# A change to a kernel

A Trainium2 kernel in raw Bass. Each change is traced through the code before it is run; then its result is given, and at the end why.

## The inputs

From the reference program:

~~~python
D_MODEL = 1024
BATCH = 1
SEQ = 1024
DEPTH = 1
DEC_BATCH = 8
DEC_SEQ = 8
PAST_LEN = 2048
PAGE_SIZE = 128
HEAD_DIM = 64
H_DIFF = 4
H_SB = 8
DIFF_W = H_DIFF * 2 * HEAD_DIM
SB_W = H_SB * HEAD_DIM
MIX_W = DIFF_W + SB_W
N_BUCKETS = 32
MAX_DISTANCE = 128
N_GROUPS = 4
EXPERTS_PER_GROUP = 4
TOP_K_INNER = 2
D_EXPERT = 256
Q_BLOCK = 128
NORM_EPS = 1e-6
SUBLN_EPS = 1e-5
kernel_name = 'hymba_diffattn_stickbreak_hmoe_step'
_drawn_inputs = setup_inputs
def setup_inputs(seed: int = 0) -> dict:
    key = jax.random.key(seed)
    ks = jax.random.split(key, 24)
    n_pages = PAST_LEN // PAGE_SIZE
    n_pool = (DEC_BATCH * n_pages * 5) // 4
    nrm = lambda k, s, sc: jax.random.normal(k, s, jnp.float32) * sc
    page_table = jax.random.permutation(ks[0], n_pool)[:DEC_BATCH * n_pages].reshape(DEC_BATCH, n_pages).astype(jnp.int32)
    return {
        'x_prompt': nrm(ks[1], (BATCH, SEQ, D_MODEL), 1.0),
        'x_sample': nrm(ks[2], (DEC_BATCH, DEC_SEQ, D_MODEL), 1.0),
        'cache_kv_diff': nrm(ks[3], (n_pool, PAGE_SIZE, DEPTH, 2, H_DIFF, 2 * HEAD_DIM), 1.0),
        'cache_kv_sb': nrm(ks[4], (n_pool, PAGE_SIZE, DEPTH, 2, H_SB, HEAD_DIM), 1.0),
        'page_table': page_table,
        'rel_bias': nrm(ks[5], (N_BUCKETS, H_DIFF), 0.5),
        'g_mix': 1.0 + nrm(ks[6], (DEPTH, D_MODEL), 0.02),
        'w_in': nrm(ks[7], (DEPTH, D_MODEL, 3 * MIX_W), D_MODEL ** -0.5),
        'lambda_q1': nrm(ks[8], (DEPTH, HEAD_DIM), 0.1),
        'lambda_k1': nrm(ks[9], (DEPTH, HEAD_DIM), 0.1),
        'lambda_q2': nrm(ks[10], (DEPTH, HEAD_DIM), 0.1),
        'lambda_k2': nrm(ks[11], (DEPTH, HEAD_DIM), 0.1),
        'subln_g': 1.0 + nrm(ks[12], (DEPTH, 2 * HEAD_DIM), 0.02),
        'w_out': nrm(ks[13], (DEPTH, MIX_W, D_MODEL), MIX_W ** -0.5),
        'g_ffn': 1.0 + nrm(ks[14], (DEPTH, D_MODEL), 0.02),
        'w_group': nrm(ks[15], (DEPTH, D_MODEL, N_GROUPS), D_MODEL ** -0.5),
        'b_group': nrm(ks[16], (DEPTH, N_GROUPS), 0.01),
        'w_erouter': nrm(ks[17], (DEPTH, D_MODEL, N_GROUPS, EXPERTS_PER_GROUP), D_MODEL ** -0.5),
        'b_erouter': nrm(ks[18], (DEPTH, N_GROUPS, EXPERTS_PER_GROUP), 0.01),
        'w_gate': nrm(ks[19], (DEPTH, N_GROUPS, EXPERTS_PER_GROUP, D_MODEL, D_EXPERT), D_MODEL ** -0.5),
        'w_up': nrm(ks[20], (DEPTH, N_GROUPS, EXPERTS_PER_GROUP, D_MODEL, D_EXPERT), D_MODEL ** -0.5),
        'w_down': nrm(ks[21], (DEPTH, N_GROUPS, EXPERTS_PER_GROUP, D_EXPERT, D_MODEL), D_EXPERT ** -0.5),
        'g_final': 1.0 + nrm(ks[22], (D_MODEL,), 0.02),
    }
def setup_inputs(seed=0):
    import zlib
    import numpy as np
    out = dict(_drawn_inputs(seed))
    spreads = {}
    factors = {'lambda_k1': 6.469,
     'lambda_q2': 6.595,
     'subln_g': 10.841,
     'b_group': 19.628,
     'b_erouter': 27.828,
     'g_final': 7.972,
     'g_ffn': 3.515}
    for name, (base, spread) in spreads.items():
        noise = np.random.default_rng([zlib.crc32(name.encode()), seed]).standard_normal(out[name].shape)
        drawn = base * np.exp(spread * noise) if base else spread * noise
        out[name] = __import__('jax').numpy.asarray(drawn.astype(out[name].dtype))
    for name, factor in factors.items():
        out[name] = (out[name] * factor).astype(out[name].dtype)
    return out
~~~

## The kernel

This version passes the check below. Parts that the changes do not touch are left out, as marked.

~~~python
import math
from contextlib import ExitStack
import numpy as np
import concourse.bass as bass
from concourse import mybir
from concourse.alu_op_type import AluOpType as ALU
ACT = mybir.ActivationFunctionType
AX = mybir.AxisListType
F32 = mybir.dt.float32
I32 = mybir.dt.int32
F32R = mybir.dt.float32r
D_MODEL = 1024
SEQ = 1024
DEC_BATCH, DEC_SEQ = 8, 8
PAST_LEN, PAGE = 2048, 128
N_PAGES = PAST_LEN // PAGE
HEAD = 64
H_DIFF, H_SB = 4, 8
HALF_W = H_DIFF * 2 * HEAD
# ... lines 20 to 27 left out
P = 128
KC = D_MODEL // P
N_SAMPLE = DEC_BATCH * DEC_SEQ
PT = SEQ // P
TILES = PT + 1
BANK = 512
BLOCKS = MIX_W // P
# ... lines 35 to 42 left out
MOE_TILES = (TOP_K * (SEQ + N_SAMPLE) + N_EXPERTS * (P - 1)) // P
class Count:
    def __init__(self, sem, per):
        self.sem, self.per = sem, per
    def after(self, turn, k):
        assert -self.per <= k < self.per
        return turn * self.per + (self.per + k + 1)
def constants(nc, ctx, t):
    t.ident = ctx.enter_context(nc.sbuf_tensor("ident", [P, P], F32))
# ... lines 52 to 66 left out
    before, t.held = t.held, ExitStack()
# ... lines 68 to 72 left out
ROLE_NAMES = ("k", "q", "v")
ROLE_COLS = {"q": 0, "k": 1, "v": 2}
GROUPS = [(kind, role) for kind in range(2) for role in ROLE_NAMES]
# ... lines 76 to 78 left out
PJ_BANKS = 3
def project_steps():
    out = []
    for g, (_, role) in enumerate(GROUPS):
# ... lines 83 to 87 left out
def project(nc, t):
    with ExitStack() as ctx:
        sems = []
        def sb(name, shape, dt=F32):
            return ctx.enter_context(nc.sbuf_tensor(name, shape, dt))
        def ps(name, shape):
            return ctx.enter_context(nc.psum_tensor(name, shape, F32))
        def sem(name):
            sems.append(t.held.enter_context(nc.semaphore(name)))
            return sems[-1]
        steps = project_steps()
        number = {step: n for n, step in enumerate(steps)}
        in_rows = {step: n for n, step in enumerate(s for s in steps if GROUPS[s[0]][1] != "q" or s[2] == BY_ROWS)}
        in_cols = {step: n for n, step in enumerate(s for s in steps if s not in in_rows)}
# ... lines 102 to 107 stand in the diff
        w_first = [sb(f"w_in_split0_{n}", [P, KC, BANK], F32R) for n in range(2)]
        by_distance = sb("bias_by_distance", [P, H_DIFF + 1, DIST])
# ... lines 110 to 118 left out
        qkT = sb("qk_transposed", [P, 3, BANK])
# ... lines 120 to 123 left out
        tr_ps = ps("kT_ps", [P, 3, BANK])
# ... lines 125 to 131 left out
        diag_done, across, row_kept = sem("rstd_diagonals_done"), sem("rstd_across"), sem("rstd_by_column_kept")
# ... lines 133 to 138 stand in the diff
        folded = [s for s in in_rows if s[1] == PT]
        w_view = t.w_in.rearrange("(k p) n -> k p n", p=P)
        assert all(t.uses.place[use] == n and use[0] == "keys" for n, use in enumerate(t.uses.order[0:AHEAD_PAGES]))
        tables = Tables(nc, ctx, sems, t, [row_ps[:, n, :] for n in range(2)], by_distance)
        by_row = list(in_rows)
        def live(n):
            return P if n < PT else N_SAMPLE
# ... lines 146 to 152 left out
        with nc.Block() as block:
            @block.sync
            def _(sp):
# ... lines 156 to 180 left out
                def store_turned(step):
                    g, tile, _ = step
# ... lines 183 to 191 stand in the diff
                    c0, c1 = CHUNKS[c]
# ... lines 193 to 198 stand in the diff
                    if k in (2, 5):
# ... lines 200 to 204 left out
                for g, (kind, role) in enumerate(GROUPS):
                    if g == len(GROUPS) - 1:
                        sp.wait_ge(pj_done, last_of(g - 1))
                        sp.wait_ge(w_lo_done, len(GROUPS) * KC)
# ... lines 209 to 214 stand in the diff
                        if g == 0:
# ... lines 216 to 224 left out
                    if role != "v":
                        store_turned(of_group[g][-1])
# ... lines 227 to 232 stand in the diff
                    pool.wait_ge(means, n + 1)
# ... lines 234 to 304 left out
            def _(dve):
# ... lines 306 to 319 left out
                def keep_turned(step):
                    n, m = turned[step], staged[step]
# ... lines 322 to 329 stand in the diff
                    dve.wait_ge(pj_done, n + 1)
# ... lines 331 to 460 left out
        t.proj_stores = [(rows_stored[u], 16 * len(row_stores[u])) for u in range(3)] + \
            [(qkT_stored[u], 16 * len(range(u, len(staged), 3))) for u in range(3)]
        t.left = sems
# ... lines 464 to 470 stand in the diff
    t.sub_g = keep("sub_g", [P, 1])
    t.pages = keep("page_ids", [1, DEC_BATCH * N_PAGES], I32)
class Tables:
    def __init__(self, nc, ctx, sems, t, banks, by_distance):
        def sb(name, shape, dt=F32):
            return ctx.enter_context(nc.sbuf_tensor(name, shape, dt))
        def sem(name):
            sems.append(t.held.enter_context(nc.semaphore(name)))
            return sems[-1]
# ... lines 480 to 490 left out
        self.zeroed, self.rb_loaded, self.lam_loaded = sem("rb_zeroed"), sem("rb_loaded"), sem("lam_loaded")
# ... lines 492 to 494 left out
        self.step, self.exps = sem("lambda_step"), sem("lambda_exps_done")
# ... lines 496 to 506 left out
    def spread(self, sp):
        t = self.t
        sp.wait_ge(self.bias_kept, H_DIFF + 1)
        sp.dma_start(t.bias_dram.rearrange("h p n -> p h n"), self.by_distance[:, :, :]).then_inc(self.bias_stored, 16)
# ... lines 511 to 517 stand in the diff
            sp.dma_start(t.near_dram[head], distances(t, head, P, NEAR)).then_inc(self.bias_stored, 16)
    def loads_done(self, sp):
        sp.wait_ge(self.near_loaded, 16 * 2 * (P // DEC_SEQ))
        sp.wait_ge(self.bias_stored, 16 * (1 + H_DIFF))
        sp.wait_ge(self.pages_loaded, 16)
    def bias(self, pe, head, banks_read):
# ... lines 524 to 527 left out
        if head >= 2:
            pe.wait_ge(self.bias_kept, head - 1)
        pe.matmul(self.banks[head % 2][:, 0:DIST], self.rb_wide[:, head, :], self.buckets[:, :], start=True, stop=True)\
# ... lines 531 to 537 stand in the diff
# ... lines 538 to 544 left out
    def keep(self, dve, head):
        dve.wait_ge(self.bias_done, head + 1)
        dve.tensor_copy(self.by_distance[:, head, :], self.banks[head % 2][:, 0:DIST]).then_inc(self.bias_kept, 1)
    def rest(self, dve):
        t, step = self.t, self.step
# ... lines 550 to 560 left out
def distances(t, head, rows, cols):
    return bass.AP(t.bias_dram.tensor, head * P * DIST + P - 1, [[DIST - 1, rows], [1, cols]])
DIFF, STICK = 0, 1
# ... lines 564 to 574 stand in the diff
V_GROUPS = (D_PAGES + PER_TURN - 1) // PER_TURN
NEW = N_PAGES
S_GROUPS = N_PAGES // 2 + 1
# ... lines 578 to 610 left out
    pages = [page_at(kind, s) for s in score_group_places(kind, g)]
# ... lines 612 to 614 left out
ORDERS = {
    DIFF: {
        "PE": ("sqsqsoqosqosqqoosqtqoqotssosusaoaaaqtqoossottoaqsatqoaausosoostoqoaaotaasstosustoqoasqasooasaqaqosot"
                "fqouqstuoqsottuoaotozsosoqataqoaotaaosssaqaosqaaqqtooazsassatosoaaataotuqousqusqootfoaataaaosaooaqoq"
                "ssaqataosqtssoaaoaqaaaoaotsqstsofsuuoaaaauooaaotaaataaotaoatazzaataf"),
        "DVE": ("bsmsmmmqskmmkqmsmmmmksnkskqmkmtnkqqqqqqkkwmmtsbnsmssmmmnmtsmntstmnksmkukmmmtusmmknsmmstmnmmnmtmstsmq"
                "nskmtqsmmwmqwmqqnqssqmmumkqksrqkbsknwtmmtfsnumummsntmmmnmktkmtnsmsmtmqnmtmmsssqmnmsmqkqmqmqnqsqqtmkk"
                "stkmsskwnmnukwrkwttubmmsummnmsmmkfntmmktmsmkkmnmsmstkqknmssqmmtmnmqqqsmqrqwtqkknwqmskmswmwfstusnumum"
                "mmutnmtntnnrttfw"),
        "ACT": ("qmmmssmqsomqmsommqmosqqmwmomomqqommqowswosssumsmmmqomqomossoosqsmmomqmmmosummomosmqoommomsmommussmom"
                "sqoqsmsmswmooqmqmsmoowwsuqqmmoomuqmomoummmosomsosqommmqoommsmmssqmmsooqmqomqmmwosssosomswowuuqmommmq"
                "ummmmoomqomomoossqmqmmssqmoosmmqsmsmomoqmoowssswmoswmummuoooummqmooo"),
    },
    STICK: {
# ... lines 629 to 648 left out
        page_scores=[(it, g) for it in firsts for g in range(S_GROUPS)],
# ... lines 650 to 652 left out
        turn=[(it, g) for it in firsts for g in range(V_GROUPS)],
        apply=[(it, s) for it in firsts for s in range(D_PAGES)],
        spread=[(it,) for it in firsts],
        rows=[(it,) for it in firsts],
# ... lines 657 to 660 left out
    for engine, letters in ORDERS[kind].items():
# ... lines 662 to 667 left out
    for step in plan:
# ... lines 669 to 672 left out
        place = len(places) % PLACES
        both = name == "page_scores" and kind == DIFF and args[0] == S_GROUPS - 2 or \
# ... lines 675 to 679 left out
def page_places(nc, ctx, t, name):
    t.page_rows = ctx.enter_context(nc.sbuf_tensor(name, [P, PAGE_PLACES, PAIR, KIND_BLOCKS, P], F32))
def head_places(nc, ctx, t):
    t.head_qT = ctx.enter_context(nc.sbuf_tensor("head_qT", [P, 2, SEQ], F32))
# ... lines 684 to 692 stand in the diff
    t.v_loaded = [ctx.enter_context(nc.semaphore(f"v_loaded{u}")) for u in range(2)]
    t.near_stick_loaded = ctx.enter_context(nc.semaphore("near_stick_loaded"))
# ... lines 695 to 703 left out
        self.order, self.place, self.turn, self.next_of, self.kind_of = [], {}, {}, {}, {}
        n, held, turns = 0, {}, [0] * PAGE_PLACES
        for kind in (DIFF, STICK):
# ... lines 707 to 718 left out
        self.place[use], self.turn[use] = place, turns[place]
        if place in held:
# ... lines 721 to 736 left out
def load_page(sp, t, use):
    name, kind, it, s = use
    place = t.uses.place[use]
# ... lines 740 to 747 stand in the diff
        at = SEQ + (it * PAIR + e) * DEC_SEQ
        sp.dma_start(t.new_v[0:DEC_SEQ, turn % 2, e, :, :], (t.new_kvd, t.new_kvs)[kind][at:at + DEC_SEQ, HALF_W:2 * HALF_W])\
          .then_inc(t.new_v_loaded[turn % 2], 16)
def attention(nc, t, kind):
    with ExitStack() as ctx:
        sems = []
        def sb(name, shape, dt=F32):
            return ctx.enter_context(nc.sbuf_tensor(f"{name}_{kind}", shape, dt))
        def ps(name, shape):
            return ctx.enter_context(nc.psum_tensor(f"{name}_{kind}", shape, F32))
        def sem(name):
            sems.append(t.held.enter_context(nc.semaphore(f"{name}_{kind}")))
            return sems[-1]
        def count(name, per):
            return Count(sem(name), per)
        qT, kT, v, oT = t.head_qT, t.head_kT, t.head_v, t.head_oT
# ... lines 764 to 772 left out
        else:
            left = sb("rest_products", [P, 2, 2, SEQ + 1])
# ... lines 775 to 784 stand in the diff
        sW = sb("sample_weights", [P, KEYS])
        o_rows_s = sb("sample_o_rows", [P, 2 * P])
        sT = sb("sample_weights_T", [P, D_PAGES, P])
        sO_ps = ps("sample_o_ps", [P, 2 * P])
        chunks = score_chunks(kind)
        n_chunks = len(chunks)
        last_chunk = [max(g for g, c in enumerate(chunks) if c[0] == i) for i in range(PT)]
        n_groups = [len(turned_groups(kind, i)) for i in range(PT)]
        groups_upto = np.cumsum(n_groups).tolist()
        orders = engine_orders(kind)
# ... lines 795 to 802 left out
        def pages_here(engine, *step):
            used = pages_of_step(kind, step)
            for use in used:
                engine.wait_ge(t.page_loaded[t.uses.place[use]], 32 * t.uses.turn[use] + 32)
            first = t.uses.place[used[0]]
            rows = t.pages_ahead if used[0] in t.uses.order[0:AHEAD_PAGES] else t.page_rows
            return rows[:, first:first + len(used), :, :, :]
        def read(*step):
            return place_read[places[step]]
        def blocks_of(*step):
            return ring[places[step]][:, :, :].rearrange("p a (b n) -> p (a b) n", n=P)
# ... lines 814 to 833 left out
        w_turned = count("weights_T_in_psum", groups_upto[-1])
        o_done = count("o_in_psum", PT)
# ... lines 836 to 850 stand in the diff
            sscan = count("sample_rest_products", S_GROUPS)
        sweighed = count("sample_weights_done", 2 if kind == DIFF else V_GROUPS)
        applied = count("pages_applied", D_PAGES)
        rows_kept = count("sample_rows_kept", 1)
        heads_done = count("sample_heads_in_psum", 1)
# ... lines 856 to 861 stand in the diff
# ... lines 862 to 905 left out
                def store(it):
# ... lines 907 to 912 left out
                    sp.dma_start(t.oT[:, it + TURNS * kind, 0:SEQ], oT[:, it % 2, :]).then_inc(oT_stored[it % 2], 16)
                steps = dict(score=score, page_scores=page_scores, apply=apply, store=store)
# ... lines 915 to 925 stand in the diff
# ... lines 926 to 955 left out
            def _(pe):
                for c in (sc_done, w_turned, o_done, sT_done, ps_done, applied, heads_done):
# ... lines 958 to 963 stand in the diff
                    place_free(pe, "score", it, i, g)
                    _, k0, k1, _ = chunks[g]
                    for u in range(2):
                        last = pe.matmul(ring[places["score", it, i, g]][:, u, 0:k1 - k0], qT[half(u), it % 2, i * P:(i + 1) * P],
                                         kT[half(u), it % 2, k0:k1], start=True, stop=True)
                    last.then_inc(sc_done.sem, 1)
                def out(it, i, n):
# ... lines 971 to 983 left out
                    if kind == DIFF:
                        pe.wait_ge(o_kept.sem, o_kept.after(it, i - 1))
                    else:
# ... lines 987 to 992 stand in the diff
                                             start=(kb == 0), stop=(kb == i))
                        else:
                            for u in range(2):
                                last = pe.matmul(o_ps[half(u), 0:P], v[:, it % 2, kb, half(u)],
                                                 wT[:, u * (i + 1) + kb, :], start=(kb == 0), stop=(kb == i))
                    last.then_inc(o_done.sem, 1)
                def turn_out(it, i):
                    pe.wait_ge(o_normed.sem, o_normed.after(it, i))
                    place_free(pe, "turn_out", it, i)
# ... lines 1002 to 1029 stand in the diff
                        pe.wait_ge(sweighed.sem, sweighed.after(it, min(g, 1)))
                    else:
                        pe.wait_ge(sweighed.sem, sweighed.after(it, g))
# ... lines 1033 to 1039 left out
                def apply(it, s):
# ... lines 1041 to 1046 left out
                    if page_at(kind, s) == NEW:
                        pe.wait_ge(t.new_v_loaded[turn % 2], 32 * (turn // 2) + 32)
                        page_v = t.new_v[:, turn % 2, :, :, :]
# ... lines 1050 to 1059 stand in the diff
                    pe.wait_ge(rows_kept.sem, rows_kept.after(it, 0))
                    for b in range(KIND_BLOCKS):
                        cols = slice(16 * b, 16 * b + 16)
                        last = pe.matmul(sO_ps[:, 0:P].rearrange("p (e c) -> p e c", e=PAIR)[:, :, cols],
# ... lines 1064 to 1073 left out
            def _(dve):
# ... lines 1075 to 1143 left out
                def turn_out(it, i):
# ... lines 1145 to 1147 left out
                    dve.tensor_scalar_mul(oT[:, it % 2, i * P:(i + 1) * P], blocks_of("turn_out", it, i)[:, 0, :], t.sub_g[:, 0:1])\
# ... lines 1149 to 1171 stand in the diff
                        dve.wait_ge(ps_done.sem, ps_done.after(it, g))
                        at, n, col = (PAGE, PAGE, 0) if g == S_GROUPS - 2 else (0, DEC_SEQ, PAGE)
                        dve.wait_ge(sweighed.sem, sweighed.after(it, -1))
# ... lines 1175 to 1188 left out
                def weigh_diff(it, n):
                    if n == 0:
                        dve.wait_ge(speaks.sem, speaks.after(it, S_GROUPS - 1))
# ... lines 1192 to 1197 stand in the diff
                    if g:
# ... lines 1199 to 1202 left out
                def share(it, g):
# ... lines 1204 to 1208 left out
                    dve.tensor_tensor(sW[:, keys], sW[:, keys], s_left[:, keys.start + 1:keys.stop + 1], ALU.mult)\
                       .then_inc(sweighed.sem, 1)
                def turn(it, g):
                    if g % 2 == 1:
# ... lines 1213 to 1233 stand in the diff
                    dve.wait_ge(heads_done.sem, heads_done.after(it, 0))
                    dve.tensor_copy(t.sample_o[:, it * PAIR:(it + 1) * PAIR, HEAD * kind:HEAD * (kind + 1)],
                                    sO_ps[:, 0:P].rearrange("p (e c) -> p e c", e=PAIR)).then_inc(so_kept.sem, 1)
# ... lines 1237 to 1247 left out
            def _(act):
# ... lines 1249 to 1332 left out
                def turn(it, g):
                    if g % 2 == 0:
                        pages = group_places(kind, g)
# ... lines 1336 to 1343 stand in the diff
                for name, *args in orders["ACT"]:
                    if name in steps:
# ... lines 1346 to 1352 stand in the diff
N_SLOTS = MOE_TILES * P
# ... lines 1354 to 1359 left out
Y_BANKS = 3
O_PLACES = 2
FAR_BLOCKS = BLOCKS - 2
ROUTE_COLS = COL_TILE
def mix_out(nc, t):
    with ExitStack() as ctx:
        sems = []
        def sb(name, shape, dt=F32):
            return ctx.enter_context(nc.sbuf_tensor(name, shape, dt))
        def ps(name, shape):
            return ctx.enter_context(nc.psum_tensor(name, shape, F32))
        def sem(name):
            sems.append(t.held.enter_context(nc.semaphore(name)))
            return sems[-1]
# ... lines 1374 to 1384 left out
        rows = t.page_rows[:, :, :, :, :].rearrange("p k e b n -> p k (e b n)")
# ... lines 1386 to 1403 left out
        zeroed, spare_stored = sem("zeroed_y"), sem("spare_rows_stored")
# ... lines 1405 to 1412 left out
        step, sums, roots = sem("sample_step"), sem("sample_sums"), sem("sample_roots")
# ... lines 1414 to 1701 left out
    def keep(name, shape, dt=F32):
        return ctx.enter_context(nc.sbuf_tensor(name, shape, dt, side="right"))
    t.rank = keep("first_wins", [P, TILES, N_GROUPS])
    t.spare = keep("spare_slots", [P, TILES])
    t.before = keep("before_less_one", [P, P])
# ... lines 1707 to 1715 left out
    for dst, src in ((t.spare, t.spare_const), (t.before, t.before_const), (t.token, t.token_const),
                     (t.sums_of_parts, t.sum_map)):
# ... lines 1718 to 1720 left out
    def keep(name, shape, dt=F32):
        return ctx.enter_context(nc.sbuf_tensor(name, shape, dt))
# ... lines 1723 to 1753 left out
        sems = []
        def sb(name, shape, dt=F32):
            return ctx.enter_context(nc.sbuf_tensor(name, shape, dt))
        def sem(name):
            sems.append(t.held.enter_context(nc.semaphore(name)))
            return sems[-1]
# ... lines 1760 to 1790 left out
        part = sb("slot_parts", [P, 2, PAIRS])
        place = sb("place_hot", [P, PAIRS, P])
# ... lines 1793 to 1798 left out
        new = sb("new_expert", [1, MOE_TILES])
# ... lines 1800 to 1807 left out
        step, gexp, wexp = sem("route_step"), sem("g_exp_done"), sem("w_exp_done")
# ... lines 1809 to 1990 left out
        sems = []
        def sb(name, shape, dt=F32):
            return ctx.enter_context(nc.sbuf_tensor(name, shape, dt))
        def ps(name, shape):
            return ctx.enter_context(nc.psum_tensor(name, shape, F32))
        def sem(name):
            sems.append(t.held.enter_context(nc.semaphore(name)))
            return sems[-1]
# ... lines 1999 to 2004 left out
        w_gu, w_dn, rows, rows_loaded = t.w_gu, t.w_dn, t.slot_rows, t.rows_loaded
# ... lines 2006 to 2034 left out
        def live(n):
            return P if n < PT else N_SAMPLE
# ... lines 2037 to 2280 left out
def host_constants():
# ... lines 2282 to 2287 left out
    table[N_BUCKETS + 1, n <= 0] = NEG
# ... lines 2289 to 2295 stand in the diff
    spare[N_SAMPLE:, PT] = N_SLOTS + np.arange(N_SAMPLE, P)
    before = np.triu(np.ones((P, P), np.float32), 1) - 1
# ... lines 2298 to 2307 left out
def step_kernel(nc, t):
    def scratch(name, shape, dt=F32):
# ... lines 2310 to 2315 stand in the diff
    t.x1 = scratch("scratch_x1", (ALL + P, D_MODEL))
    t.h2 = scratch("scratch_h2", (ALL, D_MODEL))
    t.held, t.left = ExitStack(), []
    with ExitStack() as ctx:
        constants(nc, ctx, t)
        t.logits = ctx.enter_context(nc.sbuf_tensor("logits", [P, TILES, N_LOGITS], F32))
        with ExitStack() as att:
# ... lines 2323 to 2333 left out
            t.head_oT = att.enter_context(nc.sbuf_tensor("head_oT", [P, 2, SEQ], F32))
# ... lines 2335 to 2347 left out
        with ExitStack() as parts:
            t.gu_split = parts.enter_context(nc.sbuf_tensor("w_gate_up_split", [P, 2, 2, KC, GU], F32R))
# ... lines 2350 to 2352 left out
def kernel(**inputs):
# ... lines 2354 to 2357 left out
    n_pool = a["cache_kv_diff"].shape[0]
    host = host_constants()
    x_sample = a["x_sample"].reshape(N_SAMPLE, D_MODEL)
# ... lines 2361 to 2368 stand in the diff
    for name in ("w_gate", "w_up"):
        host[name] = a[name][0].reshape(N_EXPERTS, D_MODEL, D_EXPERT)
    host["w_down"] = a["w_down"][0].reshape(N_EXPERTS, D_EXPERT, D_MODEL)
    for name in ("page_table", "rel_bias", "g_final"):
        host[name] = a[name]
    for name in ("g_mix", "w_in", "lambda_q1", "lambda_k1", "lambda_q2", "lambda_k2", "subln_g", "w_out", "g_ffn",
                 "w_group", "b_group"):
        host[name] = a[name][0]
# ... lines 2377 to 2393 left out
~~~

## The check

Each version is built for the chip and then run in the instruction-level simulator with its race detector on. The run must end, and the outputs must be finite and agree with the reference within bounds. A version can fail by a data race, a semaphore race, a deadlock, NaN or inf, wrong values, a read of memory that it has not written, or a refusal by the build. The simulator fills memory that was never written with NaN and refuses most reads of bytes that still belong to an earlier tile. The race detector takes semaphore waits and drains, with what follows from them, as order. Queue order serves between TensorE's matmuls and transposes, except in the row-tile case below; on another engine it does not order a compute instruction's write after an earlier compute instruction's read, whatever the distance. It also counts as data races, when nothing orders them, two engines on one PSUM bank and 32-partition quadrant, reads included; two matmuls from different row tiles of one tiling mode into one bank and quadrant; and two Pool instructions in which different Q7 cores both read or both write the same 16 partitions, the cores being counted from each operand's start partition. A wait on an engine's compute instruction covers its earlier compute instructions. Most reads of SBUF or PSUM bytes last written under another tensor's name are refused, padding included.

## Change 1, to the kernel above

~~~diff
--- before.py
+++ after.py
@@ -102,6 +102,7 @@
         of_group = [[s for s in steps if s[0] == g] for g in range(len(GROUPS))]
         turned = {step: n for n, step in enumerate(s for s in steps if GROUPS[s[0]][1] == "k" or s[2] == BY_ROWS)}
         staged = {step: n for n, step in enumerate(s for s in steps if s in turned or s in in_cols)}
+        by_head_after = {(2, 3): (0, "k"), (3, 3): (0, "q"), (4, 3): (1, "k"), (5, 2): (1, "q")}
         row_stores = [[s for s in in_rows if in_rows[s] % 3 == u and GROUPS[s[0]][1] != "q"] for u in range(3)]
         x_T = sb("x_T_tiles", [P, XT_PLACES, KC, P])
         w_raw = sb("w_in_now", [P, KC, BANK])
@@ -133,6 +134,7 @@
         w_hi_done, w_lo_done = sem("w_in_hi_done"), sem("w_in_lo_done")
         pj_done, rows_kept, cols_kept = sem("proj_in_psum"), sem("proj_rows_kept"), sem("proj_columns_kept")
         tr_done, tr_kept = sem("kT_in_psum"), sem("kT_kept")
+        by_head_loaded = sem("sample_by_head_loaded")
         low_taken = sem("sample_low_products_taken")
         rows_stored, qkT_stored = t.rows_stored, t.qkT_stored
         low_rows = [x_T[0:N_SAMPLE, 0, :, :].rearrange("p k c -> p (k c)")[:, 0:BANK], diag[0:N_SAMPLE, 0:BANK]]
@@ -183,9 +185,13 @@
                     n = staged[step]
                     sp.wait_ge(tr_kept, turned[step] + 1)
                     kind, role = GROUPS[g]
-                    rows = P if tile < PT else N_SAMPLE
-                    sp.dma_start((t.kT if role == "k" else t.qT)[:, kind * 4:kind * 4 + 4, tile * P:tile * P + rows],
-                                 qkT[:, n % 3, 0:4 * rows].rearrange("p (b c) -> p b c", c=rows)).then_inc(qkT_stored[n % 3], 16)
+                    if tile == PT:
+                        sp.dma_start((t.sample_kT if role == "k" else t.sample_qT_rows)[:, kind * 4:kind * 4 + 4, :, :],
+                                     qkT[:, n % 3, 0:4 * N_SAMPLE].rearrange("p (b e n) -> p b e n", b=4, e=PAIR))\
+                          .then_inc(qkT_stored[n % 3], 16)
+                        return
+                    sp.dma_start((t.kT if role == "k" else t.qT)[:, kind * 4:kind * 4 + 4, tile * P:(tile + 1) * P],
+                                 qkT[:, n % 3, :].rearrange("p (b c) -> p b c", c=P)).then_inc(qkT_stored[n % 3], 16)
                 def store_columns(step):
                     g, b, c = step
                     n = staged[step]
@@ -193,6 +199,16 @@
                     sp.wait_ge(cols_kept, in_cols[step] + 1)
                     sp.dma_start(t.qT[:, GROUPS[g][0] * 4 + b, c0:c1], qkT[:, n % 3, 0:c1 - c0])\
                       .then_inc(qkT_stored[n % 3], 16)
+                def load_by_head(kind, role):
+                    stored = staged[[s for s in turned if s[1] == PT and GROUPS[s[0]] == (kind, role)][0]]
+                    sp.wait_ge(qkT_stored[stored % 3], 16 * (stored // 3) + 16)
+                    src, dst = (t.sample_kT, t.new_kT) if role == "k" else (t.sample_qT_rows, t.sample_qT)
+                    for e in range(PAIR):
+                        for u in range(2):
+                            sp.dma_start(dst[HEAD * e:HEAD * e + HEAD, kind * KIND_HEADS + u:(kind + 1) * KIND_HEADS:2, :, :]
+                                         .rearrange("p b i n -> p b (i n)"),
+                                         src[HEAD * u:HEAD * u + HEAD, kind * KIND_BLOCKS:(kind + 1) * KIND_BLOCKS, e, :])\
+                              .then_inc(by_head_loaded, 16)
                 load_xT(0)
                 for k in range(KC):
                     load_w(0, k)
@@ -209,6 +225,8 @@
                         sp.wait_ge(tables.pages_loaded, 16)
                         t.page_ids = PageIds(nc, t)
                     for n, step in enumerate(of_group[g]):
+                        if (g, n) in by_head_after:
+                            load_by_head(*by_head_after[g, n])
                         if g == len(GROUPS) - 1:
                             for use in t.uses.order[2 * n:min(2 * n + 2, AHEAD_PAGES)]:
                                 load_page(sp, t, use)
@@ -227,6 +245,7 @@
                     if g == 1:
                         tables.spread(sp)
                 tables.loads_done(sp)
+                sp.wait_ge(by_head_loaded, 16 * 4 * PAIR * 2)
             @block.gpsimd
             def _(pool):
                 for n in range(TILES):
@@ -322,8 +341,14 @@
                     dve.wait_ge(tr_done, n + 1)
                     if m >= 3:
                         dve.wait_ge(qkT_stored[m % 3], 16 * (m // 3))
-                    scale, cols = HEAD ** -0.5 if GROUPS[step[0]][1] == "q" else 1.0, 4 * live(step[1])
-                    dve.tensor_scalar_mul(qkT[:, m % 3, 0:cols], tr_ps[:, n % 3, 0:cols], scale).then_inc(tr_kept, 1)
+                    scale = HEAD ** -0.5 if GROUPS[step[0]][1] == "q" else 1.0
+                    if step[1] < PT:
+                        dve.tensor_scalar_mul(qkT[:, m % 3, :], tr_ps[:, n % 3, :], scale).then_inc(tr_kept, 1)
+                        return
+                    out = qkT[:, m % 3, 0:4 * N_SAMPLE].rearrange("p (b e i n) -> p e b i n", b=4, e=PAIR, n=DEC_SEQ)
+                    src = tr_ps[:, n % 3, 0:4 * N_SAMPLE].rearrange("p (b i e n) -> p e b i n", b=4, e=PAIR, n=DEC_SEQ)
+                    dve.tensor_scalar_mul(out[:, 0, :, :, :], src[:, 0, :, :, :], scale)
+                    dve.tensor_scalar_mul(out[:, 1, :, :, :], src[:, 1, :, :, :], scale).then_inc(tr_kept, 1)
                 def fold_rows(step):
                     n, r = number[step], in_rows[step]
                     high, low = slice(0, N_SAMPLE), slice(N_SAMPLE, 2 * N_SAMPLE)
@@ -464,7 +489,8 @@
 def table_places(nc, ctx, t):
     def keep(name, shape, dt=F32):
         return ctx.enter_context(nc.sbuf_tensor(name, shape, dt))
-    t.q_heads = keep("sample_q_by_head", [P, DEC_BATCH, BLOCKS, 2, DEC_SEQ])
+    t.sample_qT = keep("sample_q_by_head", [P, 2 * KIND_HEADS, TURNS, DEC_SEQ])
+    t.new_kT = keep("new_keys_by_head", [P, 2 * KIND_HEADS, TURNS, DEC_SEQ])
     t.near_dec = keep("near_bias_sample", [P, 2, PAGE + DEC_SEQ])
     t.neg_lambda = keep("neg_lambda", [P, 1])
     t.row_factor = keep("row_factor", [P, 1])
@@ -511,7 +537,7 @@
         sp.wait_ge(self.bias_stored, 16)
         for n in range(P // DEC_SEQ):
             rows = slice(DEC_SEQ * n, DEC_SEQ * (n + 1))
-            for kind, head in ((DIFF, n // 2 % H_DIFF), (STICK, H_DIFF)):
+            for kind, head in ((DIFF, n // PAIR // 2), (STICK, H_DIFF)):
                 sp.dma_start(t.near_dec[rows, kind, :], distances(t, head, DEC_SEQ, PAGE + DEC_SEQ))\
                   .then_inc(self.near_loaded, 16)
         for head in range(H_DIFF):
@@ -531,7 +557,6 @@
           .then_inc(self.bias_done, 1)
     def zeros(self, dve):
         dve.memset(self.rb[0:N_BUCKETS, :], 0.0).then_inc(self.zeroed, 1)
-        dve.memset(self.t.q_heads[:, :, :, :, :], 0.0).then_inc(self.zeroed, 1)
     def widen(self, dve):
         dve.wait_ge(self.rb_loaded, 48)
         dve.tensor_copy(self.rb_wide[:, :, :], self.rb[:, :].unsqueeze(2).broadcast_to([N_BUCKETS + 2, H_DIFF + 1, P]))\
@@ -564,11 +589,12 @@
 TURNS = 4
 PAIR = 2
 KIND_BLOCKS = BLOCKS // 2
+KIND_HEADS = 2 * KIND_BLOCKS
 COL_TILE = 32
 PLACES = 3
 PER_TURN = 8
 PAGE_PLACES = 20
-AHEAD_PAGES = 14
+AHEAD_PAGES = 16
 LATE_PAGES = 7
 D_PAGES = N_PAGES + 1
 KEYS = PAST_LEN + DEC_SEQ
@@ -684,9 +710,7 @@
     t.head_kT = ctx.enter_context(nc.sbuf_tensor("head_kT", [P, 2, SEQ], F32))
     t.head_v = ctx.enter_context(nc.sbuf_tensor("head_v", [P, 2, PT, P], F32))
     t.near_stick = ctx.enter_context(nc.sbuf_tensor("near_bias_stick", [P, NEAR], F32))
-    t.new_kT = ctx.enter_context(nc.sbuf_tensor("new_keys_T", [P, BLOCKS, N_SAMPLE], F32))
     t.new_v = ctx.enter_context(nc.sbuf_tensor("new_values", [P, 2, PAIR, KIND_BLOCKS, P], F32))
-    t.new_kT_loaded = ctx.enter_context(nc.semaphore("new_keys_T_loaded"))
     t.new_v_loaded = [ctx.enter_context(nc.semaphore(f"new_values_loaded{u}")) for u in range(2)]
     t.oT_stored = [ctx.enter_context(nc.semaphore(f"oT_stored{u}")) for u in range(2)]
     t.qk_loaded = [ctx.enter_context(nc.semaphore(f"qk_loaded{u}")) for u in range(2)]
@@ -740,8 +764,11 @@
     for e in range(PAIR):
         page = t.page_ids.of(name, it * PAIR + e, page_at(kind, s))
         src = ((t.cache_kT_d, t.cache_kT_s) if name == "keys" else (t.cache_v_d, t.cache_v_s))[kind]
-        sp.dma_start(t.page_rows[:, place, e, :, :], src[bass.ds(page, 1), :, :].rearrange("a k n -> (a k) n"))\
-          .then_inc(t.page_loaded[place], 16)
+        if name == "keys":
+            dst = t.page_rows[HEAD * e:HEAD * e + HEAD, place, :, :, :].rearrange("p e b n -> p (e b n)")
+        else:
+            dst = t.page_rows[:, place, e, :, :].rearrange("p b n -> p (b n)")
+        sp.dma_start(dst, src[bass.ds(page, 1), :, :].rearrange("a k n -> (a k) n")).then_inc(t.page_loaded[place], 16)
 def load_new_values(sp, t, turn):
     kind, it = turn // TURNS, turn % TURNS
     for e in range(PAIR):
@@ -775,10 +802,11 @@
             beta = sb("betas", [P, 2, 2, SEQ])
         ring = [ps(f"turns_and_scores_ps{n}", [P, 2, BANK]) for n in range(PLACES)]
         o_ps = ps("o_ps", [P, BANK])
-        q_block = sb("q_by_block", [P, PAIR, KIND_BLOCKS, COL_TILE])
+        q_block = sb("q_by_head", [P, KIND_HEADS, COL_TILE])
         if kind == DIFF:
             sS = sb("sample_scores", [P, KEYS])
-            sstat = sb("sample_stats", [P, 6])
+            sstat = sb("sample_stats", [P, 7])
+            pair_first = sb("rows_by_pair", [P, P])
             speak = sb("sample_peaks", [P, S_GROUPS])
         else:
             s_left = sb("sample_rest_products", [P, KEYS + 1])
@@ -836,15 +864,13 @@
         if kind == STICK:
             oT_kept = count("oT_kept", PT)
         sT_done = count("sample_weights_T_in_psum", V_GROUPS)
-        q_in = sb("sample_qT", [P, BLOCKS, N_SAMPLE if kind == DIFF else 1])
-        q_in_loaded = sem("sample_qT_loaded")
         zeroed = sem("constants_written")
-        q_spread = count("q_by_block_done", 2)
+        q_spread = count("q_by_head_done", 2 * PAIR)
         ps_done = count("page_scores_in_psum", S_GROUPS)
         if kind == DIFF:
             smax = count("sample_max", 1)
             speaks = count("sample_peaks_done", S_GROUPS)
-            sinv = count("sample_inverse_sums", 3)
+            sinv = count("sample_inverse_sums", 4)
         else:
             sgates = count("sample_rest_done", S_GROUPS)
             snear = count("sample_near_masked", 1)
@@ -856,6 +882,10 @@
         so_kept = count("sample_o_kept", 1)
         def half(u):
             return slice(HEAD * u, HEAD * u + HEAD)
+        def of_pair(cols, e):
+            return cols.rearrange("p m (h e q) -> p m h e q", e=PAIR, q=DEC_SEQ)[:, :, :, e, :]
+        def by_pair(cols, e):
+            return cols.rearrange("p m (e h q) -> p m h e q", e=PAIR, q=DEC_SEQ)[:, :, :, e, :]
         with nc.Block() as block:
             @block.sync
             def _(sp):
@@ -915,11 +945,9 @@
                 if kind == DIFF:
                     for stored, stores in t.proj_stores:
                         sp.wait_ge(stored, stores)
-                    sp.dma_start(q_in[:, :, :], t.qT[:, :, SEQ:SEQ + N_SAMPLE]).then_inc(q_in_loaded, 16)
                     load_head(0)
                     for use in t.uses.order[AHEAD_PAGES:PAGE_PLACES]:
                         load_page(sp, t, use)
-                    sp.dma_start(t.new_kT[:, :, :], t.kT[:, :, SEQ:SEQ + N_SAMPLE]).then_inc(t.new_kT_loaded, 16)
                     for turn in range(2):
                         load_new_values(sp, t, turn)
                     sp.dma_start(t.near_stick[:, :], distances(t, H_DIFF, P, NEAR)).then_inc(t.near_stick_loaded, 16)
@@ -958,6 +986,7 @@
                     pe.sem_inc(c.sem, c.per)
                 if kind == DIFF:
                     pe.sem_inc(oT_done.sem, oT_done.per)
+                last_out = []
                 def score(it, i, g):
                     if g == 0:
                         pe.wait_ge(t.qk_loaded[it % 2], 32 * ((it + TURNS * kind) // 2) + 32)
@@ -987,6 +1016,7 @@
                         pe.wait_ge(oT_kept.sem, oT_kept.after(it, i - 1))
                     if i == 0:
                         pe.wait_ge(t.v_loaded[it % 2], 16 * ((it + TURNS * kind) // 2) + 16)
+                    last_out.append((it, i))
                     for kb in range(i + 1):
                         if kind == DIFF:
                             last = pe.matmul(o_ps[:, 0:P], wT[:, i % 2 * 8 + kb, :], v[:, it % 2, kb, :],
@@ -1002,28 +1032,23 @@
                     pe.transpose(blocks_of("turn_out", it, i)[:, 0, :], o_norm[:, :], t.ident[:, :]).then_inc(oT_done.sem, 1)
                 def page_scores(it, g):
                     if g == 0:
-                        pe.wait_ge(q_spread.sem, q_spread.after(it, 1))
+                        pe.wait_ge(q_spread.sem, q_spread.after(it, 2 * PAIR - 1))
                     new = not pages_of_step(kind, ("page_scores", it, g))
-                    if new:
-                        pe.wait_ge(t.new_kT_loaded, 16)
-                    else:
-                        pages = pages_here(pe, "page_scores", it, g)
+                    if not new:
+                        pages = pages_here(pe, "page_scores", it, g).rearrange("p a e b n -> p a (e b) n")
                     place_free(pe, "page_scores", it, g)
                     if not new:
                         own_wait(pe, t)
                     s_ps = ring[places["page_scores", it, g]]
                     for part in range(2):
                         for c in range(P // COL_TILE):
-                            e, b = c // 2, 2 * (c % 2) + part
-                            rows = slice(COL_TILE * c, COL_TILE * (c + 1))
-                            at = (it * PAIR + e) * DEC_SEQ
+                            h, rows = 2 * c + part, slice(COL_TILE * c, COL_TILE * (c + 1))
                             if new:
-                                out = s_ps[rows, 0, 0:DEC_SEQ]
-                                keys = t.new_kT[:, KIND_BLOCKS * kind + b, at:at + DEC_SEQ]
+                                out, keys = s_ps[rows, 0, 0:DEC_SEQ], t.new_kT[:, KIND_HEADS * kind + h, it, :]
                             else:
                                 out = s_ps[rows, 0, 0:S_KEYS].rearrange("p (a k) -> p a k", k=PAGE)
-                                keys = pages[:, :, e, b, :]
-                            last = pe.matmul(out, q_block[:, e, b, :], keys, start=(part == 0), stop=(part == 1))
+                                keys = pages[:, :, h, :]
+                            last = pe.matmul(out, q_block[:, h, :], keys, start=(part == 0), stop=(part == 1))
                     last.then_inc(ps_done.sem, 1)
                 def turn(it, g):
                     if kind == DIFF:
@@ -1050,10 +1075,16 @@
                     else:
                         page_v = pages_here(pe, "apply", it, s)[:, 0, :, :, :]
                         own_wait(pe, t)
+                    if kind == DIFF and s == D_PAGES - 1:
+                        pe.wait_ge(sinv.sem, sinv.after(it, 2))
+                        pe.wait_ge(zeroed, 1 + PAIR)
+                        if last_out:
+                            pe.wait_ge(o_kept.sem, o_kept.after(*last_out[-1]))
+                        pe.matmul(o_ps[:, P:P + 1], pair_first[:, :], sstat[:, 3:4], start=True, stop=True)
                     for c in range(P // COL_TILE):
                         rows = slice(COL_TILE * c, COL_TILE * (c + 1))
-                        b = 2 * (c % 2)
-                        last = pe.matmul(sO_ps[rows, :], sT[0:n, s, rows], page_v[0:n, c // 2, b:b + 2, :],
+                        e, b = c // 2, 2 * (c % 2)
+                        last = pe.matmul(sO_ps[rows, :], sT[0:n, s, rows], page_v[0:n, e, b:b + 2, :],
                                          start=(s == 0), stop=(s == D_PAGES - 1))
                     last.then_inc(applied.sem, 1)
                 def heads(it):
@@ -1149,23 +1180,22 @@
                        .then_inc(read("turn_out", it, i), 1)
                 def spread(it):
                     if it == 0:
-                        dve.memset(q_block[:, :, :, :], 0.0).then_inc(zeroed, 1)
+                        dve.memset(q_block[:, :, :], 0.0).then_inc(zeroed, 1)
                         if kind == DIFF:
-                            dve.wait_ge(q_in_loaded, 16)
-                            for u in range(2):
-                                for s in range(DEC_BATCH):
-                                    dve.tensor_copy(t.q_heads[half(u), s, :, u, :], q_in[half(u), :, DEC_SEQ * s:DEC_SEQ * (s + 1)])\
-                                       .then_inc(zeroed, 1)
-                            dve.wait_ge(zeroed, 1 + 2 * DEC_BATCH)
+                            for e in range(PAIR):
+                                dve.tensor_copy(by_pair(pair_first[:, :].unsqueeze(1), e), of_pair(t.ident[:, :].unsqueeze(1), e))\
+                                   .then_inc(zeroed, 1)
+                            dve.wait_ge(zeroed, 1 + PAIR)
                         else:
                             dve.memset(s_left[:, KEYS:KEYS + 1], 1.0).then_inc(zeroed, 1)
                             dve.wait_ge(zeroed, 3)
                     dve.wait_ge(ps_done.sem, ps_done.after(it, -1))
-                    for odd in range(2):
-                        dve.tensor_copy(q_block[:, :, odd::2, 16 * odd:16 * odd + 16],
-                                        t.q_heads[:, it * PAIR:(it + 1) * PAIR,
-                                                  KIND_BLOCKS * kind + odd:KIND_BLOCKS * (kind + 1):2, :, :]
-                                        .rearrange("p s b u q -> p s b (u q)")).then_inc(q_spread.sem, 1)
+                    for e in range(PAIR):
+                        for u in range(2):
+                            col = 2 * DEC_SEQ * u + DEC_SEQ * e
+                            dve.tensor_copy(q_block[half(e), u::2, col:col + DEC_SEQ],
+                                            t.sample_qT[half(e), KIND_HEADS * kind + u:KIND_HEADS * (kind + 1):2, it, :])\
+                               .then_inc(q_spread.sem, 1)
                 def page_scores(it, g):
                     s_ps = ring[places["page_scores", it, g]]
                     if kind == DIFF and g >= S_GROUPS - 2:
@@ -1192,6 +1222,15 @@
                         dve.wait_ge(sinv.sem, sinv.after(it, -1))
                         dve.tensor_reduce(sstat[:, 0:1], speak[:, :], axis=AX.X, op=ALU.max, negate=True)\
                            .then_inc(smax.sem, 1)
+                    elif n == 2:
+                        dve.wait_ge(sweighed.sem, sweighed.after(it, 1))
+                        dve.wait_ge(applied.sem, applied.after(it, -1))
+                        dve.tensor_tensor(sstat[:, 5:6], sstat[:, 1:2], sstat[:, 4:5], ALU.add).then_inc(sinv.sem, 1)
+                        dve.wait_ge(sinv.sem, sinv.after(it, 0))
+                        dve.reciprocal(sstat[:, 2:3], sstat[:, 5:6]).then_inc(sinv.sem, 1)
+                        dve.wait_ge(sinv.sem, sinv.after(it, 1))
+                        dve.tensor_tensor(sstat[:, 3:4], sstat[:, 2:3], t.row_factor[:, :], ALU.mult)\
+                           .then_inc(sinv.sem, 1)
                 def weigh_stick(it, g):
                     keys = score_keys(kind, g)
                     dve.wait_ge(sgates.sem, sgates.after(it, g))
@@ -1213,21 +1252,16 @@
                         pages = group_places(kind, g)
                         dve.wait_ge(sT_done.sem, sT_done.after(it, g))
                         dve.wait_ge(applied.sem, applied.after(it, pages[-1] - D_PAGES))
-                        dve.tensor_copy(sT[:, pages[0]:pages[-1] + 1, :], blocks_of("turn", it, g)[:, 0:len(pages), :])\
-                           .then_inc(read("turn", it, g), 1)
+                        cols = blocks_of("turn", it, g)[:, 0:len(pages), :]
+                        dve.tensor_copy(by_pair(sT[:, pages[0]:pages[-1] + 1, :], 0), of_pair(cols, 0))
+                        dve.tensor_copy(by_pair(sT[:, pages[0]:pages[-1] + 1, :], 1), of_pair(cols, 1)).then_inc(read("turn", it, g), 1)
                 def rows(it):
                     dve.wait_ge(applied.sem, applied.after(it, NEW))
                     dve.wait_ge(heads_done.sem, heads_done.after(it, -1))
                     if kind == DIFF:
-                        dve.wait_ge(sweighed.sem, sweighed.after(it, 1))
-                        dve.tensor_tensor(sstat[:, 5:6], sstat[:, 1:2], sstat[:, 4:5], ALU.add).then_inc(sinv.sem, 1)
-                        dve.wait_ge(sinv.sem, sinv.after(it, 0))
-                        dve.reciprocal(sstat[:, 2:3], sstat[:, 5:6]).then_inc(sinv.sem, 1)
-                        dve.wait_ge(sinv.sem, sinv.after(it, 1))
-                        dve.tensor_tensor(sstat[:, 3:4], sstat[:, 2:3], t.row_factor[:, :], ALU.mult)\
-                           .then_inc(sinv.sem, 1)
-                        dve.wait_ge(sinv.sem, sinv.after(it, 2))
-                        dve.tensor_scalar_mul(o_rows_s[:, :], sO_ps[:, :], sstat[:, 3:4]).then_inc(rows_kept.sem, 1)
+                        dve.tensor_copy(sstat[:, 6:7], o_ps[:, P:P + 1]).then_inc(sinv.sem, 1)
+                        dve.wait_ge(sinv.sem, sinv.after(it, 3))
+                        dve.tensor_scalar_mul(o_rows_s[:, :], sO_ps[:, :], sstat[:, 6:7]).then_inc(rows_kept.sem, 1)
                     else:
                         dve.tensor_copy(o_rows_s[:, :], sO_ps[:, :]).then_inc(rows_kept.sem, 1)
                 def heads(it):
@@ -1336,8 +1370,10 @@
                         n = page_keys(page_at(kind, pages[0]))
                         act.wait_ge(sT_done.sem, sT_done.after(it, g))
                         act.wait_ge(applied.sem, applied.after(it, pages[-1] - D_PAGES))
-                        act.activation(sT[0:n, pages[0]:pages[-1] + 1, :], blocks_of("turn", it, g)[0:n, 0:len(pages), :],
-                                       ACT.Copy).then_inc(read("turn", it, g), 1)
+                        cols = blocks_of("turn", it, g)[0:n, 0:len(pages), :]
+                        act.activation(by_pair(sT[0:n, pages[0]:pages[-1] + 1, :], 0), of_pair(cols, 0), ACT.Copy)
+                        act.activation(by_pair(sT[0:n, pages[0]:pages[-1] + 1, :], 1), of_pair(cols, 1), ACT.Copy)\
+                           .then_inc(read("turn", it, g), 1)
                 steps = dict(score=score, out=out, page_scores=page_scores, turn=turn)
                 if kind == DIFF:
                     steps |= dict(soft=soft_diff, weigh=weigh_diff)
@@ -1346,7 +1382,7 @@
                         steps[name](*args)
         if kind == STICK:
             sems += t.page_loaded + t.qk_loaded + t.v_loaded + t.oT_stored + [t.near_stick_loaded]
-            sems += t.new_v_loaded + [t.new_kT_loaded]
+            sems += t.new_v_loaded
             sems += t.rows_stored + t.qkT_stored
         t.left = sems
 N_LOGITS = N_GROUPS + N_EXPERTS
@@ -2289,7 +2325,7 @@
     mask_rows = np.zeros((2, H_DIFF + 1), np.float32)
     mask_rows[0, :H_DIFF] = 1
     mask_rows[1, H_DIFF] = 1
-    half = np.arange(P) // DEC_SEQ % 2
+    half = np.arange(P) // (PAIR * DEC_SEQ) % 2
     half_map = np.stack([1 - half, half], 1).astype(np.float32)
     rank = np.tile(np.arange(N_GROUPS, 0, -1, dtype=np.float32), (TILES, 1))
     spare = np.zeros((P, TILES), np.float32)
@@ -2310,6 +2346,8 @@
         return nc.dram_tensor(name, shape, dt).ap()
     t.qT = scratch("scratch_qT", (P, BLOCKS, ALL))
     t.kT = scratch("scratch_kT", (P, BLOCKS, ALL))
+    t.sample_qT_rows = scratch("scratch_sample_qT", (P, BLOCKS, PAIR, TURNS * DEC_SEQ))
+    t.sample_kT = scratch("scratch_sample_kT", (P, BLOCKS, PAIR, TURNS * DEC_SEQ))
     t.oT = scratch("scratch_oT", (P, BLOCKS, ALL))
     t.bias_dram = scratch("scratch_bias", (H_DIFF + 1, P, DIST))
     t.near_dram = scratch("scratch_near", (H_DIFF, P, NEAR))
@@ -2361,8 +2399,8 @@
     host["x"] = np.concatenate([a["x_prompt"].reshape(SEQ, D_MODEL), x_sample, x_sample])
     host["xT"] = host["x"].reshape(TILES, P, KC, P).transpose(0, 3, 2, 1).reshape(TILES, P, KC * P)
     for name, cache in (("d", a["cache_kv_diff"]), ("s", a["cache_kv_sb"])):
-        cache = cache.reshape(n_pool, PAGE, 2, KIND_BLOCKS, P)
-        host["cache_kT_" + name] = cache[:, :, 0].transpose(0, 3, 2, 1).reshape(n_pool, P, HALF_W)
+        cache = cache.reshape(n_pool, PAGE, 2, KIND_HEADS, HEAD)
+        host["cache_kT_" + name] = cache[:, :, 0].transpose(0, 3, 2, 1).reshape(n_pool, HEAD, KIND_HEADS * PAGE)
         host["cache_v_" + name] = cache[:, :, 1].reshape(n_pool, PAGE, HALF_W)
     host["w_erouter"] = a["w_erouter"][0].reshape(D_MODEL, N_EXPERTS)
     host["b_erouter"] = a["b_erouter"][0].reshape(N_EXPERTS)
~~~

### Trace

1. The diff, hunk by hunk.
   - `project` gains `by_head_after` and semaphore `by_head_loaded`.
   - `store_turned` sends the sample tile to `sample_kT` / `sample_qT_rows`, and `load_by_head` reads them back into `t.new_kT` / `t.sample_qT`.
   - `keep_turned` writes the sample tile in pair order with two DVE instructions.
   - `q_heads`, its memset, the old `new_kT`, `new_kT_loaded` and `q_in` go.
   - `near_dec` rows and `half_map` take the order (head, e, query).
   - `AHEAD_PAGES` goes from 14 to 16. Key pages land as 64 partitions per sample.
   - `q_block` becomes [P, 8, 32], `sstat` gets a seventh column, and `pair_first` is new.
   - Counts: `q_spread` 4, `sinv` 4.
   - PE `apply` gains a wait on `sinv` and a matmul into `o_ps[:, P:P+1]`.
   - DVE `weigh_diff` gains a branch `n == 2`, moved out of `rows`.
   - DVE and ACT `turn` copy in pair order.
   - Host key caches become [pool, 64, 8*128].

2. Do the by-head loads have written sources? `load_by_head` waits `16 * (stored // 3) + 16` on the staged place's store. It issues 2*PAIR = 4 DMAs for each of 4 calls, so 16 DMAs give 256. The final wait is `16 * 4 * PAIR * 2` = 256. The DMA destination stays within 64 partitions from 0 or 64, and every later dim steps along the row. This closes.

3. Is the score row order consistent? `h = 2 * c + part`, and the column is `16u + 8e + q`, with u the parity of h. The row is therefore 32c + 16u + 8e + q = 16h + 8e + q. `n // PAIR // 2` gives h // 2 for the diff bias, and `// (PAIR * DEC_SEQ) % 2` gives h % 2 for the half map. The unused columns of `q_block` are the memset zeros, so the two `part` matmuls add correctly. Consistent.

4. Does the weight order match `apply`? `by_pair(sT, e)` takes `of_pair(cols, e)`, so sT column (e, h, q) holds row (h, e, q). Tile c then uses `e = c // 2` and blocks from `b = 2 * (c % 2)`. `pair_first` permutes the identity's columns the same way, so its matmul carries the factor into (e, h, q). Values agree. Each copy pair in `turn` increments only on its second instruction, which covers the first.

5. Is the new PSUM column safe beside `out`? The matmul waits `o_kept.after(*last_out[-1])`. `out` also uses the same `o_ps` bank, and DVE `rows` later reads column P. By the Trainium skill's PSUM page, a `start` clears written-bits, not data, so a later `out` over columns 0:P leaves the factor. Whether an `out` between the last apply and DVE's read can collide depends partly on left-out lines 971 to 983. That is left as a possibility, not a finding.

6. Now the moved DVE arithmetic. Before the change, `rows` itself made the inverse sums. Now `weigh_diff` does so at `elif n == 2`, and PE does:
   `pe.wait_ge(sinv.sem, sinv.after(it, 2))` at `s == D_PAGES - 1`.
   DVE `rows(it)` begins with `dve.wait_ge(applied.sem, applied.after(it, NEW))`, and NEW = 16 is that very last apply. So on DVE, `weigh(it, 2)` must stand before `rows(it)`. DVE runs `ORDERS[DIFF]["DVE"]`, which the diff leaves untouched.

7. Which letters are these? Lines 612 to 614, holding the mapping, are left out, so counts must identify them. In the DVE string `b` occurs 4 times (`spread`, first letter). `q` occurs 9 times before the first `w` (`qqqqqqkkw` ends the run), 18 before the fourth, and 36 in all: `page_scores`, with S_GROUPS = 9. `r` and `f` occur 4 times each, with an `r` ahead of each `f`: `rows` and `heads`. `w` and `u` occur 12 times each: three per turn, so `weigh` and `turn` (V_GROUPS = 3).

8. Which of the two is `weigh`? The DVE's `turn` works only at g = 1, and that must precede `rows(it)`. The eighth `u` (`bmmsumm`) precedes the third `r`, while the eighth `w` (`sqrqwt`) follows it. If `w` were `turn`, turn(2, 1) would come after rows(2), and the kernel before the change could not have run. So `u` is `turn` and `w` is `weigh`. The tenth `w` also comes just after the 36th `q`, as weigh(3, 0) should. In the old code the shown `weigh_diff` branch acts at `n == 0`, so the later `w` positions were harmless.

9. Run turn 0: `kkw`, then `smmw` and `mqw` stand before `ksrq`. weigh(0, 2) is ahead of rows(0), so it proceeds. Turn 1: the fourth, fifth and sixth `w` (`knwt`, `sskw`, `nukw`) precede the second `r` (`kwrk`). It proceeds.

10. Turn 2: the seventh `w` follows the second `r` (`rkwtt`) and is weigh(2, 0). Then comes the third `r` in `qqqsqrqwt`, and only after it the eighth `w` (`rqwt`) and the ninth (`kknw`). So DVE reaches rows(2) before weigh(2, 2). rows(2) waits for apply(2, 16). PE's apply(2, 16) waits for sinv.after(2, 2), which needs three increments of turn 2 made in weigh(2, 2), behind rows(2) on the DVE queue.

11. Could another increment satisfy it? `sinv.per` = 4 and `after(2, 2)` = 2*4 + 4 + 3 = 15. The initial 4 and two full turns of 4 give 12. Turn 2 adds nothing before weigh(2, 2), the fourth increment being in rows(2) itself. The value stops at 12. DVE instructions run in queue order, and its later steps cannot overtake the blocked wait.

12. Turn 3 would be worse: the string ends `nnrttfw`, so weigh(3, 2) comes after both rows(3) and heads(3). Even if the letters of `w` and `u` were exchanged, the ninth `u` (`wfstus`) stands after the third `r`, and the same cycle appears.

13. Weighing: the bank question of step 5 is only possible, whereas the cycle between PE `apply(2, 16)` and DVE `rows(2)` is certain on every schedule, because it follows from the fixed engine orders. The run should stop in the DIFF attention at turn 2 with both engines waiting.

Verdict before the run: it deadlocks (chance of passing: 4 in 100).

### Result

The version failed with a data race.

~~~text
PsumBankConflict: PSUM bank conflict (core 0): DVE READ(o_ps_0) and the earlier PE WRITE(o_ps_0) both use PSUM bank 6, partitions 0-31, and nothing orders them: the earlier instruction is PE instruction #1732 and engine DVE is only synchronized with PE instructions through #1719.
Prior Instruction I-5789 :  PE Matmult out=[dt.float32@o_ps_0_set:[[512, 128], [1, 128]]] in=[dt.float32@head_v_set+1536:[[2048, 128], [1, 128]], dt.float32@weights_T_0_set+512:[[2048, 128], [1, 128]]] start_tensor_calc=False stop_tensor_calc=True tile_size=(128, 128) tile_position=(0, 0)  update:S[o_in_psum_0]++1
Current Instruction I-7191 : DVE TensorCopy wait:S[sample_heads_in_psum_0]>=1 out=[dt.float32@sample_stats_0_set+6:[[7, 128], [1, 1]]] in=[dt.float32@o_ps_0_set+128:[[512, 128], [1, 1]]]  update:S[sample_inverse_sums_0]++1
~~~

## Trying a fix

The message names DVE's read of `o_ps` column P in `rows(0)` (instruction I-7191) and PE matmul #1732, an `out` matmul into columns 0:P of bank 6. `rows` waits for `applied`, which covers PE only through #1719. PE's order lets `out` follow the last `apply`, and nothing holds it for this read; the new `o_ps[:, P:P + 1]` matmul set this off. The factor needs a bank whose users already alternate: the one of `sO_ps`. Its `start` must follow the page sums, or it clears their bits. Steps 7 to 12 hold too: the ninth DVE `w`, `weigh(2, 2)`, follows the third `r`, so PE and DVE would block at turn 2. The arithmetic belongs in DVE's `turn(it, 1)`, which the last applies already need.

~~~diff
--- before.py
+++ after.py
@@ -814,5 +814,6 @@
         o_rows_s = sb("sample_o_rows", [P, 2 * P])
         sT = sb("sample_weights_T", [P, D_PAGES, P])
-        sO_ps = ps("sample_o_ps", [P, 2 * P])
+        sample_bank = ps("sample_o_ps", [P, BANK])
+        sO_ps = sample_bank[:, 0:2 * P]
         chunks = score_chunks(kind)
         n_chunks = len(chunks)
@@ -987,5 +988,4 @@
                 if kind == DIFF:
                     pe.sem_inc(oT_done.sem, oT_done.per)
-                last_out = []
                 def score(it, i, g):
                     if g == 0:
@@ -1017,5 +1017,4 @@
                     if i == 0:
                         pe.wait_ge(t.v_loaded[it % 2], 16 * ((it + TURNS * kind) // 2) + 16)
-                    last_out.append((it, i))
                     for kb in range(i + 1):
                         if kind == DIFF:
@@ -1076,10 +1075,4 @@
                         page_v = pages_here(pe, "apply", it, s)[:, 0, :, :, :]
                         own_wait(pe, t)
-                    if kind == DIFF and s == D_PAGES - 1:
-                        pe.wait_ge(sinv.sem, sinv.after(it, 2))
-                        pe.wait_ge(zeroed, 1 + PAIR)
-                        if last_out:
-                            pe.wait_ge(o_kept.sem, o_kept.after(*last_out[-1]))
-                        pe.matmul(o_ps[:, P:P + 1], pair_first[:, :], sstat[:, 3:4], start=True, stop=True)
                     for c in range(P // COL_TILE):
                         rows = slice(COL_TILE * c, COL_TILE * (c + 1))
@@ -1087,4 +1080,8 @@
                         last = pe.matmul(sO_ps[rows, :], sT[0:n, s, rows], page_v[0:n, e, b:b + 2, :],
                                          start=(s == 0), stop=(s == D_PAGES - 1))
+                    if kind == DIFF and s == D_PAGES - 1:
+                        pe.wait_ge(sinv.sem, sinv.after(it, 2))
+                        pe.wait_ge(zeroed, 1 + PAIR)
+                        last = pe.matmul(sample_bank[:, 2 * P:2 * P + 1], pair_first[:, :], sstat[:, 3:4], start=True, stop=True)
                     last.then_inc(applied.sem, 1)
                 def heads(it):
@@ -1223,13 +1220,4 @@
                         dve.tensor_reduce(sstat[:, 0:1], speak[:, :], axis=AX.X, op=ALU.max, negate=True)\
                            .then_inc(smax.sem, 1)
-                    elif n == 2:
-                        dve.wait_ge(sweighed.sem, sweighed.after(it, 1))
-                        dve.wait_ge(applied.sem, applied.after(it, -1))
-                        dve.tensor_tensor(sstat[:, 5:6], sstat[:, 1:2], sstat[:, 4:5], ALU.add).then_inc(sinv.sem, 1)
-                        dve.wait_ge(sinv.sem, sinv.after(it, 0))
-                        dve.reciprocal(sstat[:, 2:3], sstat[:, 5:6]).then_inc(sinv.sem, 1)
-                        dve.wait_ge(sinv.sem, sinv.after(it, 1))
-                        dve.tensor_tensor(sstat[:, 3:4], sstat[:, 2:3], t.row_factor[:, :], ALU.mult)\
-                           .then_inc(sinv.sem, 1)
                 def weigh_stick(it, g):
                     keys = score_keys(kind, g)
@@ -1256,9 +1244,18 @@
                         dve.tensor_copy(by_pair(sT[:, pages[0]:pages[-1] + 1, :], 0), of_pair(cols, 0))
                         dve.tensor_copy(by_pair(sT[:, pages[0]:pages[-1] + 1, :], 1), of_pair(cols, 1)).then_inc(read("turn", it, g), 1)
+                        if kind == DIFF:
+                            dve.wait_ge(sweighed.sem, sweighed.after(it, 1))
+                            dve.wait_ge(applied.sem, applied.after(it, -1))
+                            dve.tensor_tensor(sstat[:, 5:6], sstat[:, 1:2], sstat[:, 4:5], ALU.add).then_inc(sinv.sem, 1)
+                            dve.wait_ge(sinv.sem, sinv.after(it, 0))
+                            dve.reciprocal(sstat[:, 2:3], sstat[:, 5:6]).then_inc(sinv.sem, 1)
+                            dve.wait_ge(sinv.sem, sinv.after(it, 1))
+                            dve.tensor_tensor(sstat[:, 3:4], sstat[:, 2:3], t.row_factor[:, :], ALU.mult)\
+                               .then_inc(sinv.sem, 1)
                 def rows(it):
                     dve.wait_ge(applied.sem, applied.after(it, NEW))
                     dve.wait_ge(heads_done.sem, heads_done.after(it, -1))
                     if kind == DIFF:
-                        dve.tensor_copy(sstat[:, 6:7], o_ps[:, P:P + 1]).then_inc(sinv.sem, 1)
+                        dve.tensor_copy(sstat[:, 6:7], sample_bank[:, 2 * P:2 * P + 1]).then_inc(sinv.sem, 1)
                         dve.wait_ge(sinv.sem, sinv.after(it, 3))
                         dve.tensor_scalar_mul(o_rows_s[:, :], sO_ps[:, :], sstat[:, 6:7]).then_inc(rows_kept.sem, 1)
~~~

PE touches the sample bank again only in `heads`, which waits for `rows_kept`, so the DVE read of the factor is covered. The factor's matmul comes after the sums and carries the `applied` increment. Moving the arithmetic to `turn(it, 1)` removes the cycle, and `sinv` keeps four increments per turn. PSUM comes to eight whole banks, which leaves no room for a tensor in left-out lines. Left-out waits of the next `apply` are the other risk. Success looks likely. Chance of passing: 82 in 100.

The patched version passed the check.

The pass confirms the new bank for the factor and that DVE's order can complete; no run tested either hunk alone, and the patched version was not run on a chip. The patch cures the fault. The forecast's "only in `heads`" is false: the next turn's `apply` writes that bank too, and its waits stand partly in left-out lines.

## Why change 1 failed

The deciding rule, from the check and the Trainium skill's PSUM page, is bank by 32-partition quadrant, not address. Before the change DVE's `rows` did not read `o_ps`. On a chip, overlapping accesses raise `PSUM_COLLISION` and the reader mostly gets wrong data, so harm is possible; not run. For the cycle, DVE's queue order is fixed, so a blocked wait also holds the later step whose increments would release it.

The trace in hindsight. Step 5 stood on the fault and left it: "That is left as a possibility, not a finding." It tested whether column P survives a later `start`, not whether a write and a read of one bank are ordered. The guard `o_kept.after(*last_out[-1])` looks backwards only, and the printed `out` waits on an earlier output, never on the new DVE read.

Step 13 then ranked the turn-2 cycle above it as certain, though the bank conflict can already occur at `rows(0)`, two sample turns earlier.

The counts behind that cycle recount correctly (target 15, value stops at 12, eighth `w` after the third `r`), but the run stopped first, so the deadlock was not shown. Steps 8 and 10 misquote the string (`sqrqwt` and `qqqsqrqwt`, where it has `qqqsmqrqwt`), which changes no count. The patched version does not have the cycle: the arithmetic stands in DVE's `turn(it, 1)`, and the eighth `u`, `turn(2, 1)`, precedes the third `r`.

To carry over. When a change borrows spare columns of a PSUM tensor that another loop keeps writing, check the next writer's wait against the new reader, by bank and quadrant, as well as the borrower's wait on earlier readers. Rank two faults by which turn reaches them first.
